# A change to a kernel

A Trainium2 kernel in Tile. Each change is traced through the code before it is run; then its result is given, and at the end why.

## The inputs

From the reference program:

~~~python
D_MODEL = 2048
BATCH = 1
SEQ = 512
DEPTH = 1
A_HEADS = 8
A_KEY_DIM = 128
A_VAL_DIM = 128
A_KEY_WIDTH = A_HEADS * A_KEY_DIM
A_WIDTH = A_HEADS * A_VAL_DIM
A_CHUNK = 32
B_GROUPS = 8
B_GROUP_DIM = 128
B_WIDTH = B_GROUPS * B_GROUP_DIM
B_CHUNK = 128
D_FF = 4 * D_MODEL
N_MOD = 6
EPS = 1e-6
IN_SIZES = (A_KEY_WIDTH, A_KEY_WIDTH, A_KEY_WIDTH, A_WIDTH, A_WIDTH, 2 * B_WIDTH, D_MODEL, D_MODEL)
IN_WIDTH = sum(IN_SIZES)
IN_SPLIT_POINTS = tuple(int(s) for s in np.cumsum(IN_SIZES)[:-1])
kernel_name = 'hybrid_hgrn2_sgu_block'
_first_inputs = setup_inputs
_narrow_inputs = setup_inputs
~~~

The reference program's inputs, by name, type and shape:

~~~text
x: float32 [1, 512, 2048]
c: float32 [1, 2048]
w_ada: float32 [1, 2048, 12288]
b_ada: float32 [1, 12288]
g_pre_mix: float32 [1, 2048]
g_post_mix: float32 [1, 2048]
g_pre_ffn: float32 [1, 2048]
g_post_ffn: float32 [1, 2048]
w_in: float32 [1, 2048, 11264]
lb_logits: float32 [2, 2, 1024]
g_hgrn_norm: float32 [1, 128]
w_a_out: float32 [1, 1024, 2048]
g_sgu_norm: float32 [1, 1024]
w_spatial: float32 [1, 8, 128, 128]
b_spatial: float32 [1, 8, 128]
w_b_out: float32 [1, 1024, 2048]
w_o: float32 [1, 2048, 2048]
w_ff1: float32 [1, 2048, 8192]
w_ff2: float32 [1, 8192, 2048]
~~~

## The kernel

This version passes the check below. Parts that the changes do not touch are left out, as marked.

~~~python
from contextlib import ExitStack
import concourse.bass as bass
import concourse.tile as tile
from concourse import mybir
from concourse.masks import make_identity
from concourse._compat import with_exitstack
F32 = mybir.dt.float32
F32R = mybir.dt.float32r
I8 = mybir.dt.int8
AF = mybir.ActivationFunctionType
ALU = mybir.AluOpType
P = 128
D = 2048
T = 512
KD = D // P
NH = 8
EPS = 1e-6
N_EARLY = 4
STEP = 512
WIDE = 1024
W_HIGH, W_LOW = 4, 3
N_PLAIN = 8
FF_GROUPS = 7
SETS = ("a11", "v1", "w2", "v4", "w3", "a12", "a22")
EARLY = ("a11", "a12", "v1", "w2", "v4", "w3", "a22")
SLOT = {"a11": 0, "a12": 1, "a22": 2, "v1": 3, "w3": 4, "w2": 5, "v4": 6}
MOD_SH1, MOD_SC1, MOD_GT1, MOD_SH2, MOD_SC2, MOD_GT2 = range(6)
FM_FW, FM_BW, FM_OG, FM_U, FM_GA, FM_GB = 0, 8, 16, 24, 32, 48
HALVES = (slice(0, 256), slice(256, 512))
FULL = slice(0, T)
@with_exitstack
def kernel_body(ctx: ExitStack, tc: tile.TileContext, ins: dict, out: bass.AP):
    nc = tc.nc
    PSUM = bass.MemoryType.PSUM
    cpool = ctx.enter_context(tc.tile_pool(name="cpool", bufs=1))
    small = ctx.enter_context(tc.tile_pool(name="small", bufs=2))
    big = ctx.enter_context(tc.tile_pool(name="big", bufs=1))
    ps_stack = ExitStack()
    ps = ps_stack.enter_context(tc.tile_pool(name="ps", bufs=4, space=PSUM))
    dram = ctx.enter_context(tc.tile_pool(name="dram", bufs=1, space=bass.MemoryType.DRAM))
    rawpool = ctx.enter_context(tc.tile_pool(name="rawpool", bufs=1))
    raw_ring, n_loads = [(rawpool, f"raw{i}") for i in range(3)], iter(range(10**6))
    stage_stack = ExitStack()
    stage = stage_stack.enter_context(tc.tile_pool(name="stage", bufs=2))
# ... lines 45 to 47 left out
    ypool = yst.enter_context(tc.tile_pool(name="ypool", bufs=1))
    vpool = hg.enter_context(tc.tile_pool(name="vpool", bufs=1))
    vtok = vpool.tile([P, 4, 1024], F32, name="vtok")
    pre_stack = ExitStack()
    x_pool = pre_stack.enter_context(tc.tile_pool(name="x_pool", bufs=1, side="right"))
    def bank(tag="mm"):
        if ps is None:
            return two_banks()[:, 0]
        return ps.tile([P, 512], F32, tag=tag, name=f"ps_{tag}")
    def two_banks():
        return ps2.tile([P, 2, 512], F32, tag="pair", name="ps_pair")
    c_bc = ypool.tile([P, D], F32, name="c_bc")
    c_row = vtok[0:1, 2:4, :].rearrange("p a b -> p (a b)")
    nc.sync.dma_start(c_row, ins["c"])
    xT = x_pool.tile([P, KD, T], F32, name="xT")
    for q in range(4):
        nc.sync.dma_start(xT[:, 4 * q : 4 * q + 4, :], ins["x"][:, 4 * q : 4 * q + 4, :])
    def const(name, shape, src):
        t = cpool.tile(shape, F32, name=name)
        nc.sync.dma_start(t, src)
        return t
# ... lines 69 to 73 left out
    G_PRE_MIX, G_POST_MIX, G_PRE_FFN, G_POST_FFN = range(4)
    ident = cpool.tile([P, P], F32, name="ident")
    make_identity(nc, ident)
    ones = cpool.tile([P, P], F32, name="ones")
    nc.vector.memset(ones, 1.0)
    mask = []
    for d in range(2):
        m = cpool.tile([P, 4, P], I8, name=f"mask{d}")
# ... lines 82 to 88 left out
    lb = cpool.tile([P, 2, NH], F32, name="lb")
    lbm = cpool.tile([P, 2, NH], F32, name="lbm")
    lmx = small.tile([P, 2, NH], F32, name="lmx", tag="lb_mx")
    le0 = small.tile([P, 2, NH], F32, name="le0", tag="lb_e0")
    le1 = small.tile([P, 2, NH], F32, name="le1", tag="lb_e1")
# ... lines 94 to 102 left out
    def rstd_bcast(stat, scale, eng=nc.vector):
        n = stat.shape[1]
        v = small.tile([P, 4], F32, tag="rs_v", name="rs_v")[:, :n]
        r = small.tile([P, 4], F32, tag="rs_r", name="rs_r")[:, :n]
        t = small.tile([P, 4], F32, tag="rs_t", name="rs_t")[:, :n]
        nc.vector.tensor_scalar(v, stat, scale, EPS, op0=ALU.mult, op1=ALU.add)
# ... lines 109 to 114 left out
        dg = small.tile([P, 4, P], F32, tag="rs_d", name="rs_d", bufs=1)[:, :n, :]
# ... lines 116 to 121 left out
        R = bank("hg")[:, : n * P]
        nc.tensor.matmul(R, ones, dg.rearrange("p a q -> p (a q)"), start=True, stop=True)
        return R
    def stat_mm(stat, sq, first, last):
        n = stat.shape[1]
        for tt in range(n):
            nc.tensor.matmul(
                stat[:, tt : tt + 1], sq[:, tt * P : (tt + 1) * P], ones[:, 0:1],
                start=(first and tt == 0), stop=last, skip_group_check=True,
            )
    def parts(src, wl=None):
        wh = stage.tile([P, wide], F32R, tag="wh", name="wh", bufs=W_HIGH)
        if wl is None:
            wl = stage.tile([P, wide], F32R, tag="wl", name="wl", bufs=n_low)
        nc.scalar.copy(wh, src)
        nc.vector.tensor_tensor(wl, src, wh.bitcast(F32), op=ALU.subtract)
        return wh, wl
    def halves(raw):
        for o in range(0, 2048, wide):
            yield (o, *parts(raw[:, o : o + wide]))
    def load_tile():
        pool, tag = raw_ring[next(n_loads) % len(raw_ring)]
        return pool.tile([P, 2048], F32, tag=tag, name="raw")
    def load_raw(src):
        raw = load_tile()
        nc.sync.dma_start(raw, src)
        return raw
    def mm3(o, wh, wl, ah, al, start, stop):
        nc.tensor.matmul(o, wh, ah, start=start, stop=False)
        nc.tensor.matmul(o, wl, ah, start=False, stop=False)
        nc.tensor.matmul(o, wh, al, start=False, stop=stop)
    def shaped(o, like):
        return o.rearrange("p (h c) -> p h c", h=2) if len(o.shape) < len(like.shape) else o
    def proj_fm(src, H, L, nk=KD, tok=FULL):
        raw = load_raw(src)
        outs = []
        for off, wh, wl in halves(raw):
            for kk in range(wide // P):
                k = (off // P + kk) % nk
                if k == 0:
                    outs.append(bank()[:, : tok.stop - tok.start])
                s = slice(kk * P, (kk + 1) * P)
                mm3(shaped(outs[-1], H[k]), wh[:, s], wl[:, s], H[k], L[k], k == 0, k == nk - 1)
        return outs
    def split(src, H, L):
        src = shaped(src, H)
        nc.scalar.copy(H, src)
        nc.vector.tensor_tensor(L, src, H.bitcast(F32), op=ALU.subtract)
    def acts():
        pairs = [big.tile([P, 2, 2, 2, 256], F32R, tag=f"a{i}", name=f"a{i}") for i in range(KD // 2)]
        return pairs, [t[:, n] for t in pairs for n in range(2)]
    def highs(tiles):
        return [a[:, :, 0, :] for a in tiles]
    def lows(tiles):
        return [a[:, :, 1, :] for a in tiles]
    def block_product(o, w, S, start, stop):
        wh, wl = parts(w)
        for i, s in enumerate(S):
            c = slice(i * P, (i + 1) * P)
            last = stop and i == len(S) - 1
            for n, (l, r) in enumerate(((wh, 0), (wl, 0), (wh, 1))):
                nc.tensor.matmul(
                    o, l[:, c], s[:, r, :], start=start and i == 0 and n == 0, stop=last and n == 2,
                    skip_group_check=True,
                )
    def plus(a, b):
        nc.vector.tensor_tensor(a, a, b, op=ALU.add)
    def seven(src1, src2, S, pool, r):
        r1, r2 = load_raw(src1), load_raw(src2)
        n = WIDE
        b11, b21, b12, b22 = r1[:, :n], r1[:, n:], r2[:, :n], r2[:, n:]
        def kept(o, name):
            t = pool.tile([P, 256], F32, tag=name, name=name)
            nc.scalar.copy(t, o)
            return t
        X, Z = bank()[:, 0:256], bank()[:, 0:256]
        block_product(X, b11, S["a11"], True, False)
        s1 = kept(X, "s1")
        plus(b11, b12)
        block_product(Z, b11, S["v1"], True, False)
        z1 = kept(Z, "z1")
# ... lines 203 to 211 left out
        Y = bank()[:, 0:256]
# ... lines 213 to 215 left out
        return X
    def gather(dst, o, first):
        if first:
            nc.scalar.copy(dst, o)
        else:
            nc.vector.tensor_tensor(dst, o, dst, op=ALU.add)
    mod = cpool.tile([P, 96], F32, name="mod")
    bada1 = cpool.tile([P, 96], F32, name="bada1")
    nc.vector.tensor_scalar(bada1, bada, 1.0, None, op0=ALU.add)
    def ada_tile(m, j, raw=None):
        i = m * KD + j
        if raw is None:
            raw = load_raw(ins["w_ada"][i])
        else:
            nc.sync.dma_start(raw, ins["w_ada"][i])
        nc.vector.scalar_tensor_tensor(
            raw, raw, 1.0, c_bc, op0=ALU.mult, op1=ALU.mult, accum_out=mod[:, i : i + 1]
        )
    ada_rest = [(m, j) for m in (MOD_GT1, MOD_SH2, MOD_SC2, MOD_GT2) for j in range(KD)]
    def ada_next(n=1):
        for _ in range(n):
            if ada_rest:
                ada_tile(*ada_rest.pop(0))
    def mcol(t, m, j):
        i = m * KD + j
        return t[:, i : i + 1]
    def mm_tm(o, k, tt, wh, wl, start, stop):
        t = slice((tt % 2) * P, (tt % 2 + 1) * P)
        h, l = A[k][:, tt // 2, 0, t], A[k][:, tt // 2, 1, t]
        nc.tensor.matmul(o, h, wh, start=start, stop=False)
        nc.tensor.matmul(o, h, wl, start=False, stop=False)
        nc.tensor.matmul(o, l, wh, start=False, stop=stop)
    s1 = cpool.tile([P, KD], F32, name="s1")
    sh1 = cpool.tile([P, KD], F32, name="sh1")
    A = acts()[1]
    AH, AL = highs(A), lows(A)
    qA = [ypool.tile([P, T], F32, tag=f"y{h}", name=f"q{h}") for h in range(NH)]
    with tc.tile_pool(name="pre", bufs=1) as pre:
# ... lines 254 to 261 left out
        R = pre.tile([P, T], F32, name="xR")
        nc.scalar.activation(R, xT[:, 0, :], AF.Square)
        for k in range(1, KD):
            sq = pre.tile([P, T], F32, tag="xsq", name="xsq", bufs=2)
# ... lines 266 to 269 left out
        R = pre.tile([P, T], F32, tag="xR", name="xR")
        nc.scalar.copy(R, rstd_bcast(stat, 1.0 / D, nc.gpsimd))
        def modulated(k):
            for m in (MOD_SC1, MOD_SH1):
                ada_tile(m, k, pre.tile([P, D], F32, tag="ada", name="ada", bufs=2))
# ... lines 275 to 286 left out
        held = [bank("hg") for _ in range(4)]
# ... lines 288 to 322 left out
        for tt in range(4):
            nc.scalar.copy(vtok[:, tt, 512:1024], held[tt])
    pre_stack.close()
    hgp = hg.enter_context(tc.tile_pool(name="hgp", bufs=1))
    m0pool = ctx.enter_context(tc.tile_pool(name="m0pool", bufs=1, side="right"))
    def slot(at, shape, name, dtype=F32):
        pool = big if at[0] == "a" else m0pool if at == "m0" else mpool if at[0] == "m" else hpool
        return pool.tile([P, *shape], dtype, tag=at, name=name)
    mg = [slot("m0", (4, T), "mg0")]
# ... lines 332 to 336 left out
    for d in range(2):
        qds.append([hgp.tile([P, 4, P], F32, name=f"qv{d}{i}") for i in range(3)])
        for q in qds[d]:
            nc.gpsimd.memset(q, 0.0)
        a = hgp.tile([P, 4, P], F32, name=f"atd{d}")
        nc.gpsimd.memset(a, 0.0)
        atd.append(a)
        z = hgp.tile([P, T], F32, name=f"zst{d}")
        nc.gpsimd.memset(z, 0.0)
        zst.append(z)
        m = hgp.tile([P, 5, 4, 4], F32, name=f"Mt{d}")
        nc.vector.memset(m, 1.0)
        Mt.append(m)
    def head_proj(h):
        sgs, sns = [], []
        for d in range(2):
            (o,) = proj_fm(ins["w_fm"][(FM_FW, FM_BW)[d] + h], AH, AL)
            sg = hgp.tile([P, T], F32, tag=f"sg{d}", name=f"sg{d}", bufs=1)
            sn = hgp.tile([P, T], F32, tag=f"sn{d}", name=f"sn{d}", bufs=1)
# ... lines 356 to 360 left out
        og = hgp.tile([P, T], F32, tag="og", name="og", bufs=2)
# ... lines 362 to 364 left out
    def head_scan(h, sgs, sns, og):
        vh = [vtok[:, b, h * P : (h + 1) * P] for b in range(4)]
        qbs, Ss = [], []
        for d in range(2):
# ... lines 369 to 377 left out
            Pc = hgp.tile([P, 4, P], F32, tag="Pc", name="Pc")
# ... lines 379 to 386 left out
            M = Mt[d]
# ... lines 388 to 393 left out
            rP = hgp.tile([P, 4, P], F32, tag="rP", name="rP")
# ... lines 395 to 398 left out
            qd = hgp.tile([P, 4, P], F32, tag="qd", name="qd")
# ... lines 400 to 414 left out
            ke = hgp.tile([P, 4, P], F32, tag="ke", name="ke")
# ... lines 416 to 433 left out
            kt = hgp.tile([P, T], F32, tag="kt", name="kt")
            kr = slice(b0 * P, b1 * P)
            nc.scalar.copy(kt[:, kr], kt_ps[:, kr])
            U = bank("hg")
# ... lines 438 to 440 left out
            S = hgp.tile([P, 3, P], F32, tag=f"S{d}", name=f"S{d}")
# ... lines 442 to 451 left out
        at = hgp.tile([P, 4, P], F32, tag="ke", name="at")
        nc.vector.tensor_tensor(at, atd[0], atd[1], op=ALU.add)
# ... lines 454 to 463 left out
        sq = hgp.tile([P, T], F32, tag="rP", name="osq")
# ... lines 465 to 468 left out
        R = rstd_bcast(st, 1.0 / P)
# ... lines 470 to 472 left out
    def gate(j, g0, dst):
        (o,) = proj_fm(ins["w_fm"][g0 + j], AH, AL)
        nc.scalar.activation(dst, o, AF.Sigmoid)
# ... lines 476 to 478 left out
    mpool = ctx.enter_context(tc.tile_pool(name="mpool", bufs=1, side="right"))
    mg += [slot(f"m{i}", (4, T), f"mg{i}") for i in range(1, 4)]
    merged += [t[:, n] for t in mg[1:] for n in range(4)]
    with tc.tile_pool(name="yhl", bufs=1) as yp:
        YH = [yp.tile([P, T], F32R, name=f"yh{h}") for h in range(NH)]
        YL = [yp.tile([P, T], F32R, name=f"yl{h}") for h in range(NH)]
# ... lines 485 to 489 left out
        for jj in range(KD // 2):
# ... lines 491 to 494 left out
    yB = [ypool.tile([P, T], F32, tag=f"y{h}", name=f"yB{h}") for h in range(NH)]
    with tc.tile_pool(name="sgu", bufs=1) as sp:
        wsT = sp.tile([P, NH, P], F32, name="wsT")
        nc.sync.dma_start(wsT, ins["w_spatial"])
        bsp = sp.tile([P, NH, P], F32, name="bsp")
        nc.sync.dma_start(bsp, ins["b_spatial"].partition_broadcast(P))
        vb = sp.tile([P, 4, 1024], F32, name="vb")
# ... lines 502 to 514 left out
        for tt in range(4):
            bst = sp.tile([P, 2, 6], F32, tag="bst", name="bst", bufs=2)
            for n in range(2):
                nc.vector.bn_stats(bst[:, n, :], vb[:, tt, n * 512 : (n + 1) * 512])
            mv = sp.tile([P, 2], F32, tag="bmv", name="bmv", bufs=2)
            nc.vector.bn_aggr(mv, bst.rearrange("p a b -> p (a b)"))
            v = sp.tile([P, 1], F32, tag="lnv", name="lnv", bufs=2)
            r = sp.tile([P, 1], F32, tag="lnr", name="lnr", bufs=2)
            t = sp.tile([P, 1], F32, tag="lnt", name="lnt", bufs=2)
# ... lines 524 to 533 left out
        for g in range(NH):
            (u_ps,) = proj_fm(ins["w_fm"][FM_U + g], AH, AL)
            u = sp.tile([P, T], F32, tag="u", name="u", bufs=2)
# ... lines 537 to 550 left out
    gate_dram = dram.tile([KD, P, T], F32, name="gate_dram")
    yst2 = ExitStack()
    yp = yst2.enter_context(tc.tile_pool(name="yhl2", bufs=1, side="right"))
    YH = [yp.tile([P, T], F32R, name=f"yh{h}") for h in range(NH)]
    YL = [yp.tile([P, T], F32R, name=f"yl{h}") for h in range(NH)]
    for h in range(NH):
        split(yB[h], YH[h], YL[h])
    with tc.tile_pool(name="gates", bufs=2) as gp:
        for j in range(KD):
            sg = gp.tile([P, T], F32, tag="gate", name="gate")
# ... lines 561 to 565 left out
    def post_gain(m, g):
        t = cpool.tile([P, KD], F32, name=f"pg{m}")
        nc.vector.tensor_tensor(t, mod[:, m * KD : (m + 1) * KD], bada[:, m * KD : (m + 1) * KD], op=ALU.add)
        nc.vector.tensor_tensor(t, t, gains[:, g, :], op=ALU.mult)
        row = dram.tile([1, D], F32, name=f"pg{m}_dram")
        nc.gpsimd.dma_start(row.rearrange("o (k p) -> p (o k)", p=P), t)
        return row
    pg1_row = post_gain(MOD_GT1, G_POST_MIX)
    pg2_row = post_gain(MOD_GT2, G_POST_FFN)
    s2 = cpool.tile([P, KD], F32, name="s2")
# ... lines 576 to 578 left out
    sh2 = cpool.tile([P, KD], F32, name="sh2")
    sl = slice(MOD_SH2 * KD, (MOD_SH2 + 1) * KD)
    nc.vector.tensor_tensor(sh2, mod[:, sl], bada[:, sl], op=ALU.add)
    hid_dram = dram.tile([N_PLAIN, P, T], F32, name="hid_dram")
    comb_dram = dram.tile([FF_GROUPS, 7, P, 4, T], F32, name="comb_dram")
    mix_dram = dram.tile([2, 7, P, 4, T], F32, name="mix_dram")
    htm_dram = dram.tile([T, D], F32, name="htm_dram")
    ff_dram = dram.tile([T, D], F32, name="ff_dram")
    NT = 256
    def hi_lo(dst, src):
        nc.scalar.copy(dst[:, :, 0], src)
        nc.vector.tensor_tensor(dst[:, :, 1], src, dst[:, :, 0].bitcast(F32), op=ALU.subtract)
    def load_set(src, at, name):
        t = slot(at, (4, 2, NT), name, F32R)
        nc.sync.dma_start(t.rearrange("p n h c -> p n (h c)").bitcast(F32), src[SLOT[name]])
        return [t[:, i] for i in range(4)]
    sets = {}
    ring = [f"a{i}" for i in range(KD // 2)]
    n_set = iter(range(10**6))
    with tc.tile_pool(name="bout", bufs=1) as bp:
        sgs = []
        def load_gate():
            if len(sgs) < KD:
                t = bp.tile([P, T], F32, tag="sg", name="sg", bufs=4)
                nc.sync.dma_start(t, gate_dram[len(sgs)])
                sgs.append(t)
        for j in range(4):
            load_gate()
        for jj in range(KD // 2):
            for i, o in enumerate(proj_fm(ins["w_b_out"][jj], YH, YL, nk=NH)):
                j = 2 * jj + i
                nc.vector.tensor_tensor(sgs[j], o, sgs[j], op=ALU.mult)
                nc.vector.tensor_tensor(merged[j], merged[j], sgs[j], op=ALU.add)
                load_gate()
            b = mg[jj // 2][:, 2 * (jj % 2) : 2 * (jj % 2) + 2].rearrange("p n (h c) -> p (n h) c", h=2)
            t = bp.tile([P, 4, NT], F32, tag="sums", name="sums")
            nc.vector.tensor_tensor(t[:, 0:2], b[:, 1::-1], b[:, 3:0:-2], op=ALU.subtract)
            nc.vector.tensor_tensor(t[:, 2], t[:, 0], b[:, 0], op=ALU.subtract)
            nc.vector.tensor_tensor(t[:, 3], b[:, 2], t[:, 2], op=ALU.add)
            c = bp.tile([P, 7, 2, NT], F32R, tag="c", name="c")
            hi_lo(c[:, 0:1], b[:, 0:1])
            hi_lo(c[:, 1:3], b[:, 2:4])
            hi_lo(c[:, 3:7], t)
            nc.gpsimd.dma_start(
                mix_dram[jj // 4, :, :, jj % 4].rearrange("s p c -> p s c"),
                c.rearrange("p s h c -> p s (h c)").bitcast(F32),
            )
            if jj == 3:
                for name in SETS:
                    sets[0, name] = load_set(mix_dram[0], ring[next(n_set)], name)
# ... lines 629 to 632 left out
    ps2 = ctx.enter_context(tc.tile_pool(name="ps2", bufs=4, space=PSUM, reuse_waits="tile"))
    stage = ctx.enter_context(tc.tile_pool(name="stage2", bufs=2, reuse_waits="tile"))
    wide, n_low = WIDE, W_LOW
    hpool = ctx.enter_context(tc.tile_pool(name="hpool", bufs=1, side="right", reuse_waits="tile"))
    raw3 = ctx.enter_context(tc.tile_pool(name="raw3", bufs=1, reuse_waits="tile"))
    raw_ring.append((raw3, "raw3"))
    raw4_stack = ExitStack()
    raw4 = raw4_stack.enter_context(tc.tile_pool(name="raw4", bufs=1, reuse_waits="tile"))
# ... lines 641 to 654 left out
    def seven_tm(blocks, tiles, S, keep, put, used, order=SETS):
        b11, b12, b22, b21 = tiles
        for i, b in enumerate(tiles):
            nc.sync.dma_start(b, blocks[i])
        last_alone = order != SETS
        bk = {}
        def prod(b, name, at, start, stop):
            if start:
                bk[at] = two_banks()
            block_product_tm(bk[at], b, S[name], start, stop)
            used(name)
            return bk[at]
        for name in order:
            if name == "a11":
                keep("x1", prod(b11, name, "X", True, False))
                plus(b11, b12)
            elif name == "v1":
                keep("z1", prod(b11, name, "Z", True, False))
                plus(b12, b22)
                plus(b11, b22)
            elif name == "w2":
                keep("x2", prod(b11, name, "X", False, False))
            elif name == "v4":
                put("c12", prod(b22, name, "Z", False, True))
            elif name == "w3":
                x = prod(b12, name, "X", False, last_alone)
                plus(b11, b21)
                put("c22", x)
                if last_alone:
                    keep("x3", x)
            elif name == "a12":
                put("c11", prod(b21, name, "Y", True, True))
            else:
                put("c21", prod(b11, name, "W" if last_alone else "X", last_alone, True))
    def rstd_of(ssq):
        v, r, t = (small.tile([P, 2], F32, tag=n, name=n)[:, : ssq.shape[1]] for n in ("nv", "nr", "nt"))
        nc.vector.tensor_reduce(v, ssq, axis=mybir.AxisListType.X, op=ALU.add)
        nc.vector.tensor_scalar(v, v, 1.0 / D, EPS, op0=ALU.mult, op1=ALU.add)
        nc.scalar.activation(r, v, AF.Sqrt)
        nc.vector.reciprocal(r, r)
        nc.vector.tensor_tensor(t, r, r, op=ALU.mult)
        nc.vector.tensor_tensor(t, t, v, op=ALU.mult)
        nc.vector.tensor_scalar(t, t, -0.5, 1.5, op0=ALU.mult, op1=ALU.add)
        nc.vector.tensor_tensor(r, r, t, op=ALU.mult)
        return r
    om = [slot(f"m{tt}", (D,), f"om{tt}") for tt in range(4)]
    ssq1 = cpool.tile([P, 4, 2], F32, name="ssq1")
    ssq2 = cpool.tile([P, 4, 2], F32, name="ssq2")
    v0 = slot("v0", (2, 2, 512), "kept")
    v1 = slot("v1", (2, 2, 512), "kept")
    kept = {"x1": v0[:, 0], "x2": v0[:, 1], "z1": v1[:, 0]}
    blocks = {"c11": (0, 0), "c12": (0, 1), "c21": (1, 0), "c22": (1, 1)}
    sums = {"x1": ("c11", ALU.add), "x2": ("c12", ALU.subtract), "z1": ("c22", ALU.add), "x3": ("c21", ALU.add)}
    def block_of(u, name):
        hf, cb = blocks[name]
        return [om[2 * hf + i][:, (2 * u + cb) * 512 : (2 * u + cb + 1) * 512] for i in range(2)]
    def keep_o(g, u, name, x):
        if g == 0:
            nc.scalar.copy(kept[name], x)
        else:
            to, op = sums[name]
            for i, o in enumerate(block_of(u, to)):
                nc.vector.tensor_tensor(o, o, x[:, i], op=op)
    def put_o(g, u, name, x):
        for i, o in enumerate(block_of(u, name)):
            if g == 0:
                if name == "c21":
                    nc.scalar.copy(o, x[:, i])
                elif name == "c11":
                    nc.vector.tensor_tensor(o, x[:, i], kept["x1"][:, i], op=ALU.add)
                elif name == "c12":
                    nc.vector.tensor_tensor(o, x[:, i], kept["x2"][:, i], op=ALU.subtract)
                else:
                    nc.vector.tensor_tensor(o, kept["z1"][:, i], x[:, i], op=ALU.subtract)
            else:
                nc.vector.tensor_tensor(o, o, x[:, i], op=ALU.subtract if name == "c22" else ALU.add)
    H, MQ = {}, {}
    M_AT = {(0, 0): "a1", (0, 1): "a2", (0, 2): "a3", (0, 3): "v0", (1, 0): "a7", (1, 1): "a0", (1, 2): "a6", (1, 3): "v1"}
    def norm_columns(tt, u, junk):
        c = slice(u * 1024, (u + 1) * 1024)
        nc.scalar.activation(junk[:, 0:1024], om[tt][:, c], AF.Square, accum_out=ssq1[:, tt, u : u + 1])
        nc.vector.tensor_tensor(om[tt][:, c], om[tt][:, c], pgrow[:, c], op=ALU.mult)
    def mix_norm(hf, xs, junk, h_at):
        tts = (2 * hf, 2 * hf + 1)
        for tt in tts:
            norm_columns(tt, 1, junk)
        r1 = rstd_of(ssq1[:, tts[0] : tts[1] + 1])
        yield
        for i, tt in enumerate(tts):
            x = xs[i]
            for n in range(2):
                c = slice(n * 1024, (n + 1) * 1024)
                nc.vector.scalar_tensor_tensor(
                    x[:, c], om[tt][:, c], r1[:, i : i + 1], x[:, c], op0=ALU.mult, op1=ALU.add
                )
                nc.scalar.activation(om[tt][:, c], x[:, c], AF.Square, accum_out=ssq2[:, tt, n : n + 1])
            nc.gpsimd.dma_start(htm_dram[tt * P : (tt + 1) * P, :], x)
            yield
        r2 = rstd_of(ssq2[:, tts[0] : tts[1] + 1])
        nc.scalar.activation(om[tts[0]], xs[0], AF.Copy, scale=r2[:, 0:1])
        nc.vector.tensor_scalar(om[tts[1]], xs[1], r2[:, 1:2], None, op0=ALU.mult)
        yield
        for i in range(2):
            H[hf, i] = slot(h_at[i], (2, 4, NT), f"h{hf}{i}")
        for q in range(4):
            pt = two_banks().rearrange("p b (n c) -> p (b n) c", n=2)
            h = H[hf, q % 2][:, q // 2]
            for n in range(4):
                k = 4 * q + n
                for i, tt in enumerate(tts):
                    nc.tensor.transpose(pt[:, n, i * P : (i + 1) * P], om[tt][:, k * P : (k + 1) * P], ident)
                nc.scalar.activation(
                    h[:, n], pt[:, n], AF.Identity, bias=sh2[:, k : k + 1], scale=s2[:, k : k + 1]
                )
            MQ[hf, q] = slot(M_AT[hf, q], (4, 2, NT), f"mq{hf}{q}", F32R)
            hi_lo(MQ[hf, q], h)
            yield
    def advance(steps, n):
        for _ in range(n):
            if next(steps, True):
                break
    def half(hf):
        return [[MQ[hf, k // 4][:, k % 4, n] for k in range(KD)] for n in range(2)]
    xs = {}
    mixing = [None, None]
    def load_x(tt, at):
        xs[tt] = slot(at, (D,), f"x{tt}")
        nc.sync.dma_start(xs[tt], ins["xt"][tt])
    for g in range(2):
        S1 = {n: sets[g, n] for n in SETS}
        for u in range(2):
            final = g == 1 and u == 1
            def used(name):
                if g == 0 and u == 1:
                    i = SETS.index(name)
                    if i == 0:
                        sets[1, SETS[0]] = load_set(mix_dram[1], "a7", SETS[0])
                    if i + 1 < len(SETS):
                        sets[1, SETS[i + 1]] = load_set(mix_dram[1], f"a{i}", SETS[i + 1])
                if final and name == "a11":
                    load_x(0, "a7")
                if final and name == "v1":
                    load_x(1, "a0")
                if final and name == "w3":
                    advance(mixing[0], 1)
            def put(name, x):
                put_o(g, u, name, x)
                if final and name == "c12":
                    mixing[0] = mix_norm(0, [xs[0], xs[1]], slot("h0", (D,), "junk"), ("h0", "h1"))
                    advance(mixing[0], 1)
            if g == 1 and u == 0:
                pgrow = slot("a6", (D,), "pgrow")
                nc.gpsimd.dma_start(pgrow, pg1_row.broadcast_to([P, D]))
            if final:
                for tt in range(4):
                    norm_columns(tt, 0, slot("h1", (D,), "junk"))
            seven_tm(
                ins["w_os"][g, u], [load_tile() for _ in range(4)], S1,
                lambda name, x: keep_o(g, u, name, x), put, used, EARLY if final else SETS,
            )
    load_x(2, "a4")
    load_x(3, "a5")
    mixing[1] = mix_norm(1, [xs[2], xs[3]], slot("v1", (D,), "junk"), ("m0", "m1"))
    advance(mixing[0], 99)
    S = {}
    KP = KD // 2
    raw_ring.pop()
    v1 = raw4.tile([P, KP, NT], F32, tag="raw4", name="v1sum")
    def combos():
        at = ({"w2": "m2", "w3": "m3", "v4": "a4"}, {"w2": "h0", "w3": "m0", "v4": "a5"})
        for i, (name, n) in enumerate((("a11", (0, 0)), ("a12", (0, 2)), ("a22", (1, 2)), ("v1", (1, 0)))):
            S[name] = [MQ[n[0], n[1] + k // 4][:, k % 4] for k in range(KP)]
        for name in ("w2", "w3", "v4"):
            S[name] = []
        for q in range(2):
            (a11, a12), (a21, a22) = [[H[hf, q][:, n] for n in range(2)] for hf in range(2)]
            v = v1[:, 4 * q : 4 * q + 4]
            w = raw3.tile([P, 2, 4, NT], F32, tag="raw3", name="wsum")
            nc.vector.tensor_tensor(v, a21, a22, op=ALU.subtract)
            nc.vector.tensor_tensor(w[:, 0], v, a11, op=ALU.subtract)
            nc.vector.tensor_tensor(w[:, 1], a11, a21, op=ALU.subtract)
            yield
            for name in ("w2", "w3", "v4"):
                t = slot(at[q][name], (4, 2, NT), f"{name}{q}", F32R)
                if name == "v4":
                    nc.vector.tensor_tensor(w[:, 0], a12, w[:, 0], op=ALU.add)
                hi_lo(t, w[:, 1 if name == "w3" else 0])
                S[name] += [t[:, k] for k in range(4)]
                yield
    tmp_stack = ExitStack()
    tmp = tmp_stack.enter_context(tc.tile_pool(name="tmp", bufs=2))
    def hidden_half(i, hf, tok):
        (o,) = proj_fm(ins["w_ff1"][i], *half(hf), tok=tok)
        r = tmp.tile([P, NT], F32, tag="relu", name="relu", bufs=3)
        nc.scalar.activation(r, o, AF.Relu)
        nc.scalar.activation(r, r, AF.Square)
        nc.sync.dma_start(hid_dram[i][:, tok], r)
    steps = mixing[1]
    for hf, tok in enumerate(HALVES):
# ... lines 854 to 865 left out
    ring = ["a1", "a2", "a7", "a0", "m2", "h0", "a4", "a5"]
    n_set = iter(range(10**6))
    def next_set(g, name):
        sets[g, name] = load_set(comb_dram[g], ring[next(n_set) % len(ring)], name)
    with tc.tile_pool(name="ev", bufs=1, reuse_waits="tile") as ev:
        for p in range(4 * FF_GROUPS):
# ... lines 872 to 885 left out
            c1 = ev.tile([P, 3, 2, NT], F32R, tag="c1", name="c1")
# ... lines 887 to 892 left out
    raw2 = ["m3", "m0", "a3", "v0"]
    hid = []
    def hidden(q):
        t = slot("v1", (4, T), "hl")
        nc.sync.dma_start(t, hid_dram[4 * q : 4 * q + 4].rearrange("n p t -> p n t"))
        for i in range(2):
            f = slot(ring[next(n_set) % len(ring)], (2, 2, 2, NT), "hid", F32R)
            for n in range(2):
                split(t[:, 2 * i + n], f[:, n, :, 0, :], f[:, n, :, 1, :])
                hid.append(f[:, n])
    s1 = slot("m1", (2, 2, 512), "s1")
    sz = slot("h1", (2, 2, 512), "sz")
    c21 = slot("a6", (2, 2, 512), "c21")[:, 0]
    for g in range(FF_GROUPS):
        S2 = {n: sets[g, n] for n in SETS}
        for u in range(2):
            kept = {"x1": s1[:, u], "x2": sz[:, 0], "z1": sz[:, 1]}
            def put(name, x):
                if name == "c21":
                    t = c21
                    nc.scalar.copy(t, x)
                elif name == "c11":
                    t = kept["x1"]
                    nc.vector.tensor_tensor(t, x, t, op=ALU.add)
                elif name == "c12":
                    t = kept["x2"]
                    nc.vector.tensor_tensor(t, x, t, op=ALU.subtract)
                else:
                    t = kept["z1"]
                    nc.vector.tensor_tensor(t, t, x, op=ALU.subtract)
                hf, cb = blocks[name]
                d = ff_dram[hf * NT : (hf + 1) * NT, (2 * u + cb) * 512 : (2 * u + cb + 1) * 512]
                d = d.rearrange("(s p) c -> p s c", p=P)
                nc.gpsimd.dma_start(d, t, **({} if g == 0 else {"accum_op": ALU.add}))
            def used(name):
                if u == 0:
                    return
                i = SETS.index(name)
                if g + 1 == FF_GROUPS:
                    if i in (1, 3):
                        hidden(i // 2)
                    return
                if i == 0:
                    next_set(g + 1, SETS[0])
                if i + 1 < len(SETS):
                    next_set(g + 1, SETS[i + 1])
            tiles = [load_tile() if u == 0 else slot(raw2[i], (2048,), "raw2") for i in range(4)]
            seven_tm(
                ins["w_ff2s"][g, u], tiles, S2, lambda name, x: nc.scalar.copy(kept[name], x), put, used
            )
    fin = ctx.enter_context(tc.tile_pool(name="fin", bufs=1))
    gain = slot("m1", (D,), "gain")
    nc.gpsimd.dma_start(gain, pg2_row.broadcast_to([P, D]))
    junk = slot("h1", (D,), "junk")
    acc = []
    for tt in range(4):
# ... lines 949 to 951 left out
    for tt in range(4):
        hr.append(slot(ring[next(n_set) % len(ring)], (D,), "hr"))
        nc.gpsimd.dma_start(hr[tt], htm_dram[tt * P : (tt + 1) * P, :])
    ssq = fin.tile([P, 4, 4], F32, name="ssq")
    def add_up(tt, fb, o):
        c = slice(fb * 512, (fb + 1) * 512)
        a = acc[tt][:, c]
        nc.vector.tensor_tensor(a, o, a, op=ALU.add)
        nc.scalar.activation(junk[:, 0:512], a, AF.Square, accum_out=ssq[:, tt, fb : fb + 1])
        nc.vector.tensor_tensor(a, a, gain[:, c], op=ALU.mult)
    def finish(tt):
        r = rstd_of(ssq[:, tt : tt + 1])
        for fb in range(4):
            c = slice(fb * 512, (fb + 1) * 512)
            nc.vector.scalar_tensor_tensor(
                hr[tt][:, c], acc[tt][:, c], r, hr[tt][:, c], op0=ALU.mult, op1=ALU.add
            )
            nc.sync.dma_start(out[tt, :, c], hr[tt][:, c])
    def last_mm(o, k, tt, wh, wl):
        t = slice((tt % 2) * P, (tt % 2 + 1) * P)
        h, l = hid[k][:, tt // 2, 0, t], hid[k][:, tt // 2, 1, t]
        nc.tensor.matmul(o, h, wh, start=k == 0, stop=False)
        nc.tensor.matmul(o, h, wl, start=False, stop=False)
        nc.tensor.matmul(o, l, wh, start=False, stop=k == N_PLAIN - 1)
    for fb in range(4):
        o = [t[:, n] for t in (two_banks(), two_banks()) for n in range(2)]
        parts_of = {}
        def weights(k):
            if k % 4 == 0:
                raw = load_raw(ins["w_ff2p"][fb, k // 4])
                for j in range(2):
                    extra = slot("v1", (2, WIDE), "wl", F32R)[:, 0] if fb == 3 and k // 2 + j == 3 else None
                    parts_of[k // 2 + j] = parts(raw[:, j * WIDE : (j + 1) * WIDE], extra)
            c = slice((k % 2) * 512, (k % 2 + 1) * 512)
            return [w[:, c] for w in parts_of[k // 2]]
# ... lines 987 to 1000 left out
def kernel(**inputs):
# ... lines 1002 to 1005 left out
    def fm(w, nk):
        n = w.shape[1] // P
        return w.reshape(nk, P, n, P).transpose(2, 1, 0, 3).reshape(n, P, nk * P)
# ... lines 1009 to 1013 left out
    def pairs(w):
        f = fm(w, NH)
        return f.reshape(KD // 2, 2, P, NH * P).transpose(0, 2, 1, 3).reshape(KD // 2, P, 2048)
# ... lines 1017 to 1022 left out
    def blocks_of(w, groups):
        w = w.reshape(groups, 4, 2, P, 2, 2, 512).transpose(0, 4, 2, 5, 3, 1, 6)
        w = np.stack([w[:, :, i, j] for i, j in ((0, 0), (0, 1), (1, 1), (1, 0))], axis=2)
        return w.reshape(groups, 2, 4, P, 2048)
# ... lines 1027 to 1056 left out
    ins = {
        k: nc.dram_tensor(f"in_{k}_dram", v.shape, mybir.dt.from_np(v.dtype), kind="ExternalInput").ap()
        for k, v in arrays.items()
    }
    out = nc.dram_tensor("out_0_dram", (4, P, D), F32, kind="ExternalOutput").ap()
# ... lines 1062 to 1067 left out
~~~

## The check

Each version is built for the chip and then run in the instruction-level simulator with its race detector on. The run must end, and the outputs must be finite and agree with the reference within bounds. A version can fail by a data race, a semaphore race, a deadlock, NaN or inf, wrong values, a read of memory that it has not written, or a refusal by the build. The simulator fills memory that was never written with NaN and refuses most reads of bytes that still belong to an earlier tile. Tile gives a tile its slot at its first write; tiles of one tag take their slots in the order in which the code first writes them, while other ready work may be reordered; a deadlock over slots is found when the kernel is built.

## Change 1, to the kernel above

~~~diff
--- before.py
+++ after.py
@@ -39,7 +39,7 @@
     ps = ps_stack.enter_context(tc.tile_pool(name="ps", bufs=4, space=PSUM))
     dram = ctx.enter_context(tc.tile_pool(name="dram", bufs=1, space=bass.MemoryType.DRAM))
     rawpool = ctx.enter_context(tc.tile_pool(name="rawpool", bufs=1))
-    raw_ring, n_loads = [(rawpool, f"raw{i}") for i in range(3)], iter(range(10**6))
+    raw_ring, n_loads = [(rawpool, "raw")], iter(range(10**6))
     stage_stack = ExitStack()
     stage = stage_stack.enter_context(tc.tile_pool(name="stage", bufs=2))
     wide, n_low = STEP, W_HIGH
@@ -140,8 +140,10 @@
         for o in range(0, 2048, wide):
             yield (o, *parts(raw[:, o : o + wide]))
     def load_tile():
-        pool, tag = raw_ring[next(n_loads) % len(raw_ring)]
-        return pool.tile([P, 2048], F32, tag=tag, name="raw")
+        return raw_tile(raw_ring[next(n_loads) % len(raw_ring)])
+    def raw_tile(at):
+        pool, tag = at
+        return pool.tile([P, 2048], F32, tag=tag, name="raw", bufs=3 if tag == "raw" else 1)
     def load_raw(src):
         raw = load_tile()
         nc.sync.dma_start(raw, src)
@@ -581,7 +583,6 @@
     nc.vector.tensor_tensor(sh2, mod[:, sl], bada[:, sl], op=ALU.add)
     hid_dram = dram.tile([N_PLAIN, P, T], F32, name="hid_dram")
     comb_dram = dram.tile([FF_GROUPS, 7, P, 4, T], F32, name="comb_dram")
-    mix_dram = dram.tile([2, 7, P, 4, T], F32, name="mix_dram")
     htm_dram = dram.tile([T, D], F32, name="htm_dram")
     ff_dram = dram.tile([T, D], F32, name="ff_dram")
     NT = 256
@@ -592,40 +593,55 @@
         t = slot(at, (4, 2, NT), name, F32R)
         nc.sync.dma_start(t.rearrange("p n h c -> p n (h c)").bitcast(F32), src[SLOT[name]])
         return [t[:, i] for i in range(4)]
+    def blocks_of_pairs(m):
+        return {f"a{h + 1}{n + 1}": mg[m][:, n::2, HALVES[h]] for h in range(2) for n in range(2)}
+    def pair_sums(m, to):
+        b = blocks_of_pairs(m)
+        for name, x, y, op in (
+            ("v1", b["a21"], b["a22"], ALU.subtract), ("w3", b["a11"], b["a21"], ALU.subtract),
+            ("w2", to["v1"], b["a11"], ALU.subtract), ("v4", b["a12"], to["w2"], ALU.add),
+        ):
+            nc.vector.tensor_tensor(to[name], x, y, op=op)
+            yield
+    def as_set(t):
+        return [t[:, i] for i in range(4)]
+    def advance(steps, n):
+        for _ in range(n):
+            if next(steps, True):
+                break
     sets = {}
-    ring = [f"a{i}" for i in range(KD // 2)]
-    n_set = iter(range(10**6))
     with tc.tile_pool(name="bout", bufs=1) as bp:
+        first = {n: slot(f"a{i}", (4, 2, NT), n, F32R) for i, n in enumerate(SETS)}
+        for n in SETS:
+            sets[0, n] = as_set(first[n])
+        def first_sets(m):
+            t = bp.tile([P, 4, 2, NT], F32, tag="sums", name="sums")
+            src = {n: t[:, i] for i, n in enumerate(("v1", "w3", "w2", "v4"))}
+            yield from pair_sums(m, src)
+            src.update(blocks_of_pairs(m))
+            for n in SETS:
+                hi_lo(first[n][:, 2 * m : 2 * m + 2], src[n])
+                yield
         sgs = []
         def load_gate():
             if len(sgs) < KD:
                 t = bp.tile([P, T], F32, tag="sg", name="sg", bufs=4)
-                nc.sync.dma_start(t, gate_dram[len(sgs)])
+                nc.gpsimd.dma_start(t, gate_dram[len(sgs)])
                 sgs.append(t)
         for j in range(4):
             load_gate()
+        making = iter(())
         for jj in range(KD // 2):
             for i, o in enumerate(proj_fm(ins["w_b_out"][jj], YH, YL, nk=NH)):
                 j = 2 * jj + i
                 nc.vector.tensor_tensor(sgs[j], o, sgs[j], op=ALU.mult)
                 nc.vector.tensor_tensor(merged[j], merged[j], sgs[j], op=ALU.add)
                 load_gate()
-            b = mg[jj // 2][:, 2 * (jj % 2) : 2 * (jj % 2) + 2].rearrange("p n (h c) -> p (n h) c", h=2)
-            t = bp.tile([P, 4, NT], F32, tag="sums", name="sums")
-            nc.vector.tensor_tensor(t[:, 0:2], b[:, 1::-1], b[:, 3:0:-2], op=ALU.subtract)
-            nc.vector.tensor_tensor(t[:, 2], t[:, 0], b[:, 0], op=ALU.subtract)
-            nc.vector.tensor_tensor(t[:, 3], b[:, 2], t[:, 2], op=ALU.add)
-            c = bp.tile([P, 7, 2, NT], F32R, tag="c", name="c")
-            hi_lo(c[:, 0:1], b[:, 0:1])
-            hi_lo(c[:, 1:3], b[:, 2:4])
-            hi_lo(c[:, 3:7], t)
-            nc.gpsimd.dma_start(
-                mix_dram[jj // 4, :, :, jj % 4].rearrange("s p c -> p s c"),
-                c.rearrange("p s h c -> p s (h c)").bitcast(F32),
-            )
-            if jj == 3:
-                for name in SETS:
-                    sets[0, name] = load_set(mix_dram[0], ring[next(n_set)], name)
+                advance(making, 3)
+            if jj in (1, 3):
+                advance(making, 99)
+                making = first_sets(jj // 2)
+        advance(making, 99)
     yst2.close()
     stage_stack.close()
     ps_stack.close()
@@ -675,10 +691,11 @@
             elif name == "w2":
                 keep("x2", prod(b11, name, "X", False, False))
             elif name == "v4":
-                put("c12", prod(b22, name, "Z", False, True))
+                z = prod(b22, name, "Z", False, True)
+                plus(b11, b21)
+                put("c12", z)
             elif name == "w3":
                 x = prod(b12, name, "X", False, last_alone)
-                plus(b11, b21)
                 put("c22", x)
                 if last_alone:
                     keep("x3", x)
@@ -686,50 +703,43 @@
                 put("c11", prod(b21, name, "Y", True, True))
             else:
                 put("c21", prod(b11, name, "W" if last_alone else "X", last_alone, True))
+            yield
     def rstd_of(ssq):
         v, r, t = (small.tile([P, 2], F32, tag=n, name=n)[:, : ssq.shape[1]] for n in ("nv", "nr", "nt"))
         nc.vector.tensor_reduce(v, ssq, axis=mybir.AxisListType.X, op=ALU.add)
         nc.vector.tensor_scalar(v, v, 1.0 / D, EPS, op0=ALU.mult, op1=ALU.add)
-        nc.scalar.activation(r, v, AF.Sqrt)
-        nc.vector.reciprocal(r, r)
+        nc.vector.tensor_scalar(r, v, -0.5, None, op0=ALU.pow)
         nc.vector.tensor_tensor(t, r, r, op=ALU.mult)
         nc.vector.tensor_tensor(t, t, v, op=ALU.mult)
         nc.vector.tensor_scalar(t, t, -0.5, 1.5, op0=ALU.mult, op1=ALU.add)
         nc.vector.tensor_tensor(r, r, t, op=ALU.mult)
         return r
-    om = [slot(f"m{tt}", (D,), f"om{tt}") for tt in range(4)]
+    OM_AT = ("m0", "m1", "v0", "v1")
+    om = [slot(OM_AT[tt], (D,), f"om{tt}") for tt in range(4)]
     ssq1 = cpool.tile([P, 4, 2], F32, name="ssq1")
     ssq2 = cpool.tile([P, 4, 2], F32, name="ssq2")
-    v0 = slot("v0", (2, 2, 512), "kept")
-    v1 = slot("v1", (2, 2, 512), "kept")
-    kept = {"x1": v0[:, 0], "x2": v0[:, 1], "z1": v1[:, 0]}
     blocks = {"c11": (0, 0), "c12": (0, 1), "c21": (1, 0), "c22": (1, 1)}
-    sums = {"x1": ("c11", ALU.add), "x2": ("c12", ALU.subtract), "z1": ("c22", ALU.add), "x3": ("c21", ALU.add)}
-    def block_of(u, name):
+    sums = {"x1": ("c11", 1.0), "x2": ("c12", -1.0), "z1": ("c22", 1.0), "x3": ("c21", 1.0)}
+    def add_o(g, u, name, x, sign, first):
         hf, cb = blocks[name]
-        return [om[2 * hf + i][:, (2 * u + cb) * 512 : (2 * u + cb + 1) * 512] for i in range(2)]
-    def keep_o(g, u, name, x):
-        if g == 0:
-            nc.scalar.copy(kept[name], x)
-        else:
-            to, op = sums[name]
-            for i, o in enumerate(block_of(u, to)):
-                nc.vector.tensor_tensor(o, o, x[:, i], op=op)
-    def put_o(g, u, name, x):
-        for i, o in enumerate(block_of(u, name)):
-            if g == 0:
-                if name == "c21":
-                    nc.scalar.copy(o, x[:, i])
-                elif name == "c11":
-                    nc.vector.tensor_tensor(o, x[:, i], kept["x1"][:, i], op=ALU.add)
-                elif name == "c12":
-                    nc.vector.tensor_tensor(o, x[:, i], kept["x2"][:, i], op=ALU.subtract)
-                else:
-                    nc.vector.tensor_tensor(o, kept["z1"][:, i], x[:, i], op=ALU.subtract)
+        for i in range(2):
+            o = om[2 * hf + i][:, (2 * u + cb) * 512 : (2 * u + cb + 1) * 512]
+            if first:
+                nc.scalar.activation(o, x[:, i], AF.Copy, scale=sign)
             else:
-                nc.vector.tensor_tensor(o, o, x[:, i], op=ALU.subtract if name == "c22" else ALU.add)
+                nc.vector.tensor_tensor(o, o, x[:, i], op=ALU.add if sign > 0 else ALU.subtract)
+    def unit(g, u, tiles, order, put=None, used=None):
+        def last(name, x):
+            add_o(g, u, name, x, -1.0 if name == "c22" else 1.0, g == 0 and name == "c21")
+            if put is not None:
+                put(name)
+        return seven_tm(
+            ins["w_os"][g, u], tiles, {n: sets[g, n] for n in SETS},
+            lambda name, x: add_o(g, u, sums[name][0], x, sums[name][1], g == 0),
+            last, used or (lambda n: None), order,
+        )
     H, MQ = {}, {}
-    M_AT = {(0, 0): "a1", (0, 1): "a2", (0, 2): "a3", (0, 3): "v0", (1, 0): "a7", (1, 1): "a0", (1, 2): "a6", (1, 3): "v1"}
+    M_AT = {(0, 0): "a1", (0, 1): "a2", (0, 2): "a3", (0, 3): "m2", (1, 0): "a7", (1, 1): "a0", (1, 2): "a6", (1, 3): "m3"}
     def norm_columns(tt, u, junk):
         c = slice(u * 1024, (u + 1) * 1024)
         nc.scalar.activation(junk[:, 0:1024], om[tt][:, c], AF.Square, accum_out=ssq1[:, tt, u : u + 1])
@@ -769,10 +779,6 @@
             MQ[hf, q] = slot(M_AT[hf, q], (4, 2, NT), f"mq{hf}{q}", F32R)
             hi_lo(MQ[hf, q], h)
             yield
-    def advance(steps, n):
-        for _ in range(n):
-            if next(steps, True):
-                break
     def half(hf):
         return [[MQ[hf, k // 4][:, k % 4, n] for k in range(KD)] for n in range(2)]
     xs = {}
@@ -780,48 +786,63 @@
     def load_x(tt, at):
         xs[tt] = slot(at, (D,), f"x{tt}")
         nc.sync.dma_start(xs[tt], ins["xt"][tt])
-    for g in range(2):
-        S1 = {n: sets[g, n] for n in SETS}
-        for u in range(2):
-            final = g == 1 and u == 1
-            def used(name):
-                if g == 0 and u == 1:
-                    i = SETS.index(name)
-                    if i == 0:
-                        sets[1, SETS[0]] = load_set(mix_dram[1], "a7", SETS[0])
-                    if i + 1 < len(SETS):
-                        sets[1, SETS[i + 1]] = load_set(mix_dram[1], f"a{i}", SETS[i + 1])
-                if final and name == "a11":
-                    load_x(0, "a7")
-                if final and name == "v1":
-                    load_x(1, "a0")
-                if final and name == "w3":
-                    advance(mixing[0], 1)
-            def put(name, x):
-                put_o(g, u, name, x)
-                if final and name == "c12":
-                    mixing[0] = mix_norm(0, [xs[0], xs[1]], slot("h0", (D,), "junk"), ("h0", "h1"))
-                    advance(mixing[0], 1)
-            if g == 1 and u == 0:
-                pgrow = slot("a6", (D,), "pgrow")
-                nc.gpsimd.dma_start(pgrow, pg1_row.broadcast_to([P, D]))
-            if final:
-                for tt in range(4):
-                    norm_columns(tt, 0, slot("h1", (D,), "junk"))
-            seven_tm(
-                ins["w_os"][g, u], [load_tile() for _ in range(4)], S1,
-                lambda name, x: keep_o(g, u, name, x), put, used, EARLY if final else SETS,
-            )
+    sum_tiles = [slot(f"h{i}", (2, 4, NT), f"sums{i}") for i in range(2)]
+    src = {n: sum_tiles[i // 2][:, i % 2] for i, n in enumerate(("v1", "w3", "w2", "v4"))}
+    def second_sums():
+        for m in (2, 3):
+            yield from pair_sums(m, {n: t[:, 2 * m - 4 : 2 * m - 2] for n, t in src.items()})
+    def second_set(name, at):
+        t = slot(at, (4, 2, NT), name, F32R)
+        if name in src:
+            hi_lo(t, src[name])
+        else:
+            for m in (2, 3):
+                hi_lo(t[:, 2 * m - 4 : 2 * m - 2], blocks_of_pairs(m)[name])
+        sets[1, name] = as_set(t)
+    making = second_sums()
+    for _ in unit(0, 0, [load_tile() for _ in range(4)], SETS):
+        advance(making, 2)
+    def used(name):
+        i = SETS.index(name)
+        if i == 0:
+            second_set(SETS[0], "a7")
+        if i + 1 < len(SETS):
+            second_set(SETS[i + 1], f"a{i}")
+    for _ in unit(0, 1, [load_tile() for _ in range(4)], SETS, None, used):
+        pass
+    pgrow = slot("a6", (D,), "pgrow")
+    nc.gpsimd.dma_start(pgrow, pg1_row.broadcast_to([P, D]))
+    def put(name):
+        if name == "c12":
+            mixing[0] = mix_norm(0, [xs[0], xs[1]], slot("h1", (D,), "junk"), ("h0", "h1"))
+            advance(mixing[0], 1)
+    def used(name):
+        if name == "a11":
+            load_x(0, "a7")
+        if name == "v1":
+            load_x(1, "a0")
+    at = [(raw3, "raw3"), (raw4, "raw4")] + [(rawpool, "raw")] * 2
+    left = unit(1, 0, [raw_tile(a) for a in at], EARLY)
+    advance(left, 5)
+    for tt in range(2):
+        norm_columns(tt, 0, slot("h1", (D,), "junk"))
+    right = unit(1, 1, [raw_tile((rawpool, "raw")) for _ in range(3)] + [slot("h0", (D,), "raw")], EARLY, put, used)
+    advance(right, 5)
+    for side in (left, left, right, right):
+        advance(side, 1)
+        advance(mixing[0], 1)
+    for tt in range(2, 4):
+        norm_columns(tt, 0, slot("m3", (D,), "junk"))
     load_x(2, "a4")
     load_x(3, "a5")
-    mixing[1] = mix_norm(1, [xs[2], xs[3]], slot("v1", (D,), "junk"), ("m0", "m1"))
+    mixing[1] = mix_norm(1, [xs[2], xs[3]], slot("m3", (D,), "junk"), ("m0", "m1"))
     advance(mixing[0], 99)
     S = {}
     KP = KD // 2
     raw_ring.pop()
     v1 = raw4.tile([P, KP, NT], F32, tag="raw4", name="v1sum")
     def combos():
-        at = ({"w2": "m2", "w3": "m3", "v4": "a4"}, {"w2": "h0", "w3": "m0", "v4": "a5"})
+        at = ({"w2": "v0", "w3": "v1", "v4": "a4"}, {"w2": "h0", "w3": "m0", "v4": "a5"})
         for i, (name, n) in enumerate((("a11", (0, 0)), ("a12", (0, 2)), ("a22", (1, 2)), ("v1", (1, 0)))):
             S[name] = [MQ[n[0], n[1] + k // 4][:, k % 4] for k in range(KP)]
         for name in ("w2", "w3", "v4"):
@@ -863,7 +884,7 @@
     tmp_stack.close()
     raw4_stack.close()
     raw_ring.append((raw3, "raw3"))
-    ring = ["a1", "a2", "a7", "a0", "m2", "h0", "a4", "a5"]
+    ring = ["a1", "a2", "a7", "a0", "v0", "h0", "a4", "a5"]
     n_set = iter(range(10**6))
     def next_set(g, name):
         sets[g, name] = load_set(comb_dram[g], ring[next(n_set) % len(ring)], name)
@@ -890,10 +911,10 @@
                     comb_dram[p // 4, a:b, :, p % 4].rearrange("s p c -> p s c"),
                     c.rearrange("p s h c -> p s (h c)").bitcast(F32),
                 )
-    raw2 = ["m3", "m0", "a3", "v0"]
+    raw2 = ["v1", "m0", "a3", "m2"]
     hid = []
     def hidden(q):
-        t = slot("v1", (4, T), "hl")
+        t = slot("h1", (4, T), "hl")
         nc.sync.dma_start(t, hid_dram[4 * q : 4 * q + 4].rearrange("n p t -> p n t"))
         for i in range(2):
             f = slot(ring[next(n_set) % len(ring)], (2, 2, 2, NT), "hid", F32R)
@@ -901,12 +922,13 @@
                 split(t[:, 2 * i + n], f[:, n, :, 0, :], f[:, n, :, 1, :])
                 hid.append(f[:, n])
     s1 = slot("m1", (2, 2, 512), "s1")
-    sz = slot("h1", (2, 2, 512), "sz")
-    c21 = slot("a6", (2, 2, 512), "c21")[:, 0]
+    z1 = slot("m3", (2, 2, 512), "z1")[:, 0]
+    last2 = slot("a6", (2, 2, 512), "c21")
+    c21 = last2[:, 0]
     for g in range(FF_GROUPS):
         S2 = {n: sets[g, n] for n in SETS}
         for u in range(2):
-            kept = {"x1": s1[:, u], "x2": sz[:, 0], "z1": sz[:, 1]}
+            kept = {"x1": s1[:, u], "x2": last2[:, 1], "z1": z1}
             def put(name, x):
                 if name == "c21":
                     t = c21
@@ -937,9 +959,10 @@
                 if i + 1 < len(SETS):
                     next_set(g + 1, SETS[i + 1])
             tiles = [load_tile() if u == 0 else slot(raw2[i], (2048,), "raw2") for i in range(4)]
-            seven_tm(
+            steps = seven_tm(
                 ins["w_ff2s"][g, u], tiles, S2, lambda name, x: nc.scalar.copy(kept[name], x), put, used
             )
+            advance(steps, 99)
     fin = ctx.enter_context(tc.tile_pool(name="fin", bufs=1))
     gain = slot("m1", (D,), "gain")
     nc.gpsimd.dma_start(gain, pg2_row.broadcast_to([P, D]))
@@ -980,7 +1003,7 @@
             if k % 4 == 0:
                 raw = load_raw(ins["w_ff2p"][fb, k // 4])
                 for j in range(2):
-                    extra = slot("v1", (2, WIDE), "wl", F32R)[:, 0] if fb == 3 and k // 2 + j == 3 else None
+                    extra = slot("m3", (2, WIDE), "wl", F32R)[:, 0] if fb == 3 and k // 2 + j == 3 else None
                     parts_of[k // 2 + j] = parts(raw[:, j * WIDE : (j + 1) * WIDE], extra)
             c = slice((k % 2) * 512, (k % 2 + 1) * 512)
             return [w[:, c] for w in parts_of[k // 2]]
~~~

### Trace

**1. The hunks in order.**
- `raw_ring` becomes one entry `(rawpool, "raw")`. `raw_tile` gives tag "raw" 3 bufs and any other tag 1.
- `mix_dram` goes. `blocks_of_pairs`, `pair_sums`, `first_sets` build set 0 in tags a0 to a6 from `mg[0]`, `mg[1]`. `c` goes and `sums` becomes (4, 2, 256). Gate loads move to gpsimd.
- `seven_tm` becomes a generator, and `plus(b11, b21)` moves ahead of w3.
- `rstd_of` uses `ALU.pow`.
- `om` moves to m0, m1, v0, v1. The `kept` tiles go and `add_o` accumulates in `om`. `M_AT` (0,3) and (1,3) move to m2 and m3.
- The unit loop is unrolled: two whole units, then left and right interleaved in EARLY order.
- Later tags are permuted (v0, v1, m2, m3, h1), and z1 and x2 are re-homed.

**2. Set 0 contents.** Old `b` flattened (n h): index 2 was n=1, h=0, under `SLOT["a12"]`. `f"a{h + 1}{n + 1}"` gives the same block. Old t[0] was b[1]-b[3] = a21-a22, now v1; t[1] was b[0]-b[1], now w3; w2 = v1-a11; v4 = a12+w2. These match. For m=0, `n::2` gives pairs 0 and 1, written at `first[n][:, 0:2]`; m=1 fills 2:4. By the last `advance(making, 99)` m=1 is finished, before the units. `sums` plus `c` was 4+14 KiB; `sums` is now 8 KiB, so space falls.

**3. Second set.** `second_sums` has 8 yields and unit (0,0) advances it 2 in each of 7 steps, so it ends in time. `used` in unit (0,1) puts SETS[i+1] in a_i, just vacated by SETS[i], and a11 in a7. All seven names exist before `unit(1, 0, ...)` reads `sets[g, n]`.

**4. Accumulation.** With g=0, c12 starts as -x2 and gains x; c22 starts as z1 and loses x; c21 is copied first from its closing product. With g=1 in EARLY order, x3 adds to c21 and then W adds to it. Every first read of `om` follows a write. ScalarE computes func(scale*in+bias), so the negated copy is legal.

**5. Moved plus.** In SETS, b11 has served w2 before `plus(b11, b21)`, and a12 reads b21 unchanged. In EARLY, a12 runs earlier. The values stand.

**6. Interleaved units.** Left takes raw3, raw4, raw, raw. Its five steps are a11, a12, v1, w2, v4, and the moved plus ends its use of b21. Right takes three raw tiles plus h0: one raw slot is free, and the other two follow left's b22 and b21. No cycle arises here. In PSUM, left's X stays open while right opens X, Y and Z, which is four pairs against bufs=4. Tile allocates from a free pool, and left's Y and Z are released by then. Left's W can follow right's released Y or Z. `put("c12")` in right's fifth step sets `mixing[0]` before the side loop advances it.

**7. Slots of the mix.** h1 junk follows `sums1`, whose readers are in unit (0,1). H[0,0] in h0 follows right's b21, finished at v4. m2 and m3 follow the last `second_set`. In combos, v0 and v1 replace m2 and m3, which formerly held om2 and om3, so the roles carry over. `z1` in m3 follows the end of MQ(1,3), and `hl` in h1 follows the last `c0`.

**8. Raw ring in the first two units.** The question is which tiles `[load_tile() for _ in range(4)]` gives now. The old list had raw0, raw1, raw2 and then `raw_ring.append((raw3, "raw3"))`: at least four distinct entries, so four consecutive calls gave four distinct slots. The new list is `[(rawpool, "raw")]` and, after the append, `[raw, raw3]`. Three slots stand behind one ring entry, but the index is still `% len(raw_ring)`. Four calls give raw, raw3, raw, raw3 or the reverse. Tag raw3 has `bufs=... else 1`.

**9. Consequence with two entries.** `seven_tm` loads all four: `b11, b12, b22, b21 = tiles`.
- With an odd starting count, b11 and b22 share raw3. The DMA into b22 waits for b11's release, while `plus(b11, b22)` must read b22 and write b11. That is a slot cycle.
- With an even starting count, b12 and b21 share raw3. The load of b21 waits for w3, b12's last reader. The moved `plus(b11, b21)` is coded before w3 but no data edge joins it to w3, so ready w3 work may be moved ahead. That case can be scheduled, although slowly.

Visible loads suggest an even count: 64 w_fm tiles, 64 of `ada_rest` and eight of `w_b_out`. Omitted lines prevent a full count.

**10. Consequence with three entries.** Lines 641 to 654 are left out, so whether raw4 also joins the ring is unseen. The explicit `tag="raw4"` on `v1sum` hints at it, while the single printed `raw_ring.pop()` followed by a re-append of raw3 hints against it. If it joins, starts advance by 4 mod 3 = 1, so one of the two units must start at raw3 or raw4. Its b11 and b21 would then share a single slot, and `plus(b11, b21)` needs both while b11 is read again at a22: a certain cycle.

**11. FF units.** `load_tile() if u == 0` draws four again from the raw/raw3 ring, meeting the same single raw3 slot twice. Earlier two-tile uses in `seven` draw raw and raw3 once each.

**12. Remaining.** `pow` with -0.5 on a positive mean square plus EPS is finite, and the Newton step follows. The Trainium skill does not say whether `pow` is accepted there; nothing shows a refusal. The gpsimd gate loads are plain DMAs between DRAM and SBUF, which SWDGE handles.

**13. Weighing.** Values, sets and the interleaving close. The open fault is the ring: one entry stands for three slots, so four simultaneously live tiles take raw3 twice. It is a slot cycle for an odd start or for a ring holding raw4, and survivable only for an even two-entry start with reordering around the moved plus. The forecast is a deadlock found at the build, with moderate confidence because the deciding count rests partly on omitted lines.

Verdict before the run: it deadlocks (chance of passing: 38 in 100).

### Result

The version deadlocked.

~~~text
DeadlockException: Deadlock detected!
Tile pgrow_9965 (needed by I-9966, InstDMACopy from kernel.py::814) is waiting for a slot of tag 'a6' of pool 'big' (bufs=1); all of that tag's slots are held by a22_8750.
Tile x0_10199 (needed by I-10200, InstDMACopy from kernel.py::788) is waiting for a slot of tag 'a7' of pool 'big' (bufs=1); all of that tag's slots are held by a11_9726.
Tile a22_9924 (needed by I-9925, InstTensorCopy from kernel.py::590) is waiting for a slot of tag 'a5' of pool 'big' (bufs=1); all of that tag's slots are held by a12_8749.
Tile raw_9688 (needed by I-9692, InstDMACopy from kernel.py::674) is waiting for a slot of tag 'raw3' of pool 'raw3' (bufs=1); all of that tag's slots are held by raw_9685.
Tile x1_10272 (needed by I-10273, InstDMACopy from kernel.py::788) is waiting for a slot of tag 'a0' of pool 'big' (bufs=1); all of that tag's slots are held by v1_9731.
Tile raw_10159 (needed by I-10163, InstDMACopy from kernel.py::674) is waiting for a slot of tag 'raw' (without tag= or offset=, a tile's tag is its name) of pool 'rawpool' (bufs=3); all of that tag's slots are held by raw_10158, raw_9969, raw_9970.
Tile x2_10550 (needed by I-10551, InstDMACopy from kernel.py::788) is waiting for a slot of tag 'a4' of pool 'big' (bufs=1); all of that tag's slots are held by a12_9884.
If the tiles on a line above must be live at the same time, raise bufs= for their tag or give some of them another tag.
  line 1085, in kernel: with tile.TileContext(nc) as tc:
~~~

## Trying a fix

Step 10 found it: `raw_9688`, loaded by I-9692 as `b21`, waits for "raw3", held by `raw_9685`, the unit's `b11` three loads earlier. The other lines follow from that stall. The ring needs three entries for the three "raw" slots.

~~~diff
--- before.py
+++ after.py
@@ -40,5 +40,5 @@
     dram = ctx.enter_context(tc.tile_pool(name="dram", bufs=1, space=bass.MemoryType.DRAM))
     rawpool = ctx.enter_context(tc.tile_pool(name="rawpool", bufs=1))
-    raw_ring, n_loads = [(rawpool, "raw")], iter(range(10**6))
+    raw_ring, n_loads = [(rawpool, "raw")] * 3, iter(range(10**6))
     stage_stack = ExitStack()
     stage = stage_stack.enter_context(tc.tile_pool(name="stage", bufs=2))
~~~

With raw3 and, likely, raw4 appended, five entries stand for five slots, so any four consecutive loads hold distinct ones; with raw4 gone, four entries cover four slots in the feed-forward units. Space is unchanged, and the pops and appends meet the old ring's length. The interleaved units, first reached now, need four PSUM pairs and three raw slots, which suffice with released slots reused freely. The `pow` line and omitted code remain risks. Chance of passing: 86 in 100.

The patched version was refused by the build.

~~~text
DOES NOT COMPILE: (TensorScalarPtr: I-10357)Source Kernel "kernel:"File "kernel.py",line 711 [INTERNAL_ERROR] [NCC_IXCG864] ISA check failed
 6# 0x0000558BF1EEC59B in bin/walrus_driver
[cut]
~~~

### A second try, on top of the first

The first fault is gone: the build passed the slot check and reached code generation, where a second fault shows. The message refuses I-10357, a TensorScalarPtr at line 711, with NCC_IXCG864, an ISA check; the trace below it is cut. Counting on from line 674, the load in `seven_tm`, line 711 is the change's `nc.vector.tensor_scalar(r, v, -0.5, None, op0=ALU.pow)` in `rstd_of`. The form alone is not the cause: `bada1` uses the same call with one immediate, `None` and `ALU.add` in the version that passes. The `ALU.pow` operation is what differs. The repair has to give `r` the inverse square root in a form that builds, so only this line goes back to `Sqrt` and `reciprocal`; no other printed line uses `pow`.

~~~diff
--- before.py
+++ after.py
@@ -709,5 +709,6 @@
         nc.vector.tensor_reduce(v, ssq, axis=mybir.AxisListType.X, op=ALU.add)
         nc.vector.tensor_scalar(v, v, 1.0 / D, EPS, op0=ALU.mult, op1=ALU.add)
-        nc.vector.tensor_scalar(r, v, -0.5, None, op0=ALU.pow)
+        nc.scalar.activation(r, v, AF.Sqrt)
+        nc.vector.reciprocal(r, r)
         nc.vector.tensor_tensor(t, r, r, op=ALU.mult)
         nc.vector.tensor_tensor(t, t, v, op=ALU.mult)
~~~

The two restored lines built in the passing version and write the same `r`, which the Newton step then refines, so the refused instruction is gone. No tile is added, and Tile orders ScalarE's write before `reciprocal`. What remains is the first simulated run of the interleaved units: the accumulation in `om`, the moved tags and PSUM pairs were traced without a fault. A left-out line with `pow` or wrong values would still fail. Chance of passing: 88 in 100.

The patched version passed the check.

The run confirms both repairs by the check; the patched version was not run on a chip. The patch cures the slot cycle and adds no order there. It gives up the change's `ALU.pow` in `rstd_of` and keeps its merged tag and interleaved units. The first try guessed at left-out lines for raw4's entry. Naming tiles by `raw_tile`, as `left` does, in the first two units would be another place, but the feed-forward units also draw four tiles by `load_tile` and may need the same; this was not run.

## Why change 1 failed

A tile waits until a slot of its tag is free, as the message shows; tiles that a unit needs at once must therefore not draw the same single slot. Before the change raw0, raw1 and raw2 were separate entries, so the draw could not return to raw3 within four tiles.

The second rule is the build's: an operation that the enum offers may still be refused in a given instruction. The ISA check refused the power in `tensor_scalar`; `Sqrt` and `reciprocal` had built before.

On a chip. The build stops while the instructions are being ordered, so no program exists and nothing reaches a chip.

The trace in hindsight. Step 10 decided it, but offered the three-entry ring only as a branch, because the raw4 append was left out. The result settles that the ring had three entries, since raw3 came round again three loads later; that the third was raw4 is inferred from the tags, because the append is not printed.

Step 8's "after the append, `[raw, raw3]`" is therefore false for these units, and its "Four calls give raw, raw3, raw, raw3 or the reverse" does not describe them: the failing unit drew raw3 first and fourth, most likely with raw4 and raw between. Step 9's "With two entries" analysis does not apply there, and step 13's "survivable only for an even two-entry start with reordering" is moot.

Step 12 passed over the second fault with "nothing shows a refusal": the build refused that line once the deadlock was gone. The passing run bears out step 6's "No cycle arises here" for the interleaved units. Step 11's fault in the FF units was not run alone; in the patched version the ring there likely holds three raws and raw3, which are four slots, though lines between are left out.

To carry over. When several single-slot ring entries are merged into one tag with more bufs, keep one ring entry per slot, or check that the largest group of tiles that must be live together draws no tag more often than it has bufs. A build that stops early may hide a refused instruction, so judge each new operation separately.
